# A change to a kernel

A Trainium2 kernel in Tile. Each change is traced through the code before it is run; then its result is given, and at the end why.

## The inputs

From the reference program:

~~~python
D_MODEL = 1024
BATCH = 1
SEQ = 256
DEPTH = 2
N_A_LAYERS = DEPTH // 2
N_B_LAYERS = DEPTH - N_A_LAYERS
EPS = 1e-6
D_RNN = D_MODEL
RG_HEADS = 4
RG_BLOCK = D_RNN // RG_HEADS
CONV_W = 4
RG_C = 8.0
HEAD_DIM = 128
N_HEADS = D_MODEL // HEAD_DIM
D_ATT = N_HEADS * HEAD_DIM
MOBA_BLOCK = 256
MOBA_TOPK = 3
Q_CHUNK = 16
NEG_INF = -1e30
kernel_name = 'hawk_moba_yoco_hybrid'
_drawn_inputs = setup_inputs
def setup_inputs(seed: int = 0) -> dict:
    key = jax.random.key(seed)
    ks = jax.random.split(key, 24)
    f32 = jnp.float32
    def nrm(k, shape, scale):
        return scale * jax.random.normal(k, shape, f32)
    a0 = jax.random.uniform(ks[12], (N_A_LAYERS, D_RNN), f32, 0.9, 0.999)
    s0 = a0 ** (1.0 / RG_C)
    return {
        'x': nrm(ks[0], (BATCH, SEQ, D_MODEL), 1.0),
        'c': nrm(ks[1], (BATCH, D_MODEL), 1.0),
        'mod_w': nrm(ks[2], (DEPTH, D_MODEL, 3 * D_MODEL), 0.5 * D_MODEL ** -0.5),
        'mod_b': nrm(ks[3], (DEPTH, 3 * D_MODEL), 0.02),
        'norm_g': 1.0 + nrm(ks[4], (DEPTH, D_MODEL), 0.02),
        'rg_w_in': nrm(ks[5], (N_A_LAYERS, D_MODEL, 2 * D_RNN), D_MODEL ** -0.5),
        'rg_conv_w': nrm(ks[6], (N_A_LAYERS, CONV_W, D_RNN), CONV_W ** -0.5),
        'rg_conv_b': nrm(ks[7], (N_A_LAYERS, D_RNN), 0.01),
        'rg_w_a': nrm(ks[8], (N_A_LAYERS, RG_HEADS, RG_BLOCK, RG_BLOCK), RG_BLOCK ** -0.5),
        'rg_b_a': nrm(ks[9], (N_A_LAYERS, D_RNN), 0.01),
        'rg_w_x': nrm(ks[10], (N_A_LAYERS, RG_HEADS, RG_BLOCK, RG_BLOCK), RG_BLOCK ** -0.5),
        'rg_b_x': nrm(ks[11], (N_A_LAYERS, D_RNN), 0.01),
        'rg_lambda': jnp.log(s0) - jnp.log1p(-s0),
        'rg_w_out': nrm(ks[13], (N_A_LAYERS, D_RNN, D_MODEL), D_RNN ** -0.5),
        'kv_norm_g': 1.0 + nrm(ks[14], (D_MODEL,), 0.02),
        'kv_mod_w': nrm(ks[15], (D_MODEL, 2 * D_MODEL), 0.5 * D_MODEL ** -0.5),
        'kv_mod_b': nrm(ks[16], (2 * D_MODEL,), 0.02),
        'w_kv': nrm(ks[17], (D_MODEL, 2 * D_ATT), D_MODEL ** -0.5),
        'att_w_in': nrm(ks[18], (N_B_LAYERS, D_MODEL, 2 * D_ATT), D_MODEL ** -0.5),
        'att_w_out': nrm(ks[19], (N_B_LAYERS, D_ATT, D_MODEL), D_ATT ** -0.5),
        'final_norm_g': 1.0 + nrm(ks[20], (D_MODEL,), 0.02),
    }
def setup_inputs(seed=0):
    import zlib
    import numpy as np
    out = dict(_drawn_inputs(seed))
    spreads = {}
    factors = {'norm_g': 8.0,
     'rg_conv_b': 7.406,
     'rg_b_a': 8.0,
     'rg_b_x': 8.0,
     'kv_norm_g': 8.0,
     'kv_mod_b': 8.0,
     'final_norm_g': 2.957}
    for name, (base, spread) in spreads.items():
        noise = np.random.default_rng([zlib.crc32(name.encode()), seed]).standard_normal(out[name].shape)
        drawn = base * np.exp(spread * noise) if base else spread * noise
        out[name] = jnp.asarray(drawn.astype(out[name].dtype))
    for name, factor in factors.items():
        out[name] = (out[name] * factor).astype(out[name].dtype)
    return out
~~~

## The kernel

This version passes the check below.

~~~python
import math
from contextlib import ExitStack
import concourse.bass as bass
import concourse.tile as tile
from concourse import mybir
from concourse.masks import make_identity
from concourse._compat import with_exitstack
F32 = mybir.dt.float32
F32R = mybir.dt.float32r
BF16 = mybir.dt.bfloat16
I32 = mybir.dt.int32
AF = mybir.ActivationFunctionType
ALU = mybir.AluOpType
AX = mybir.AxisListType
P = 128
D = 1024
KT = D // P
S = 256
ST = S // P
NH = 8
EPS = 1e-6
NEG = -1e30
NRAW = 11
NSPL = 3
NAHEAD = 2
NWARM = 30
MOD_ON_PE = {"m0", "mk", "g0"}
@with_exitstack
def kernel_body(ctx: ExitStack, tc: tile.TileContext, x, c, mod_w, mod_b, norm_g,
                       rg_w_in, rg_conv_w, rg_conv_b, rg_w_a, rg_b_a, rg_w_x, rg_b_x,
                       rg_lambda, rg_w_out, kv_norm_g, kv_mod_w, kv_mod_b, w_kv,
                       att_w_in, att_w_out, final_norm_g, out):
    nc = tc.nc
    V, A, PE, G = nc.vector, nc.scalar, nc.tensor, nc.gpsimd
    const = ctx.enter_context(tc.tile_pool(name="const", bufs=1))
    act = ctx.enter_context(tc.tile_pool(name="act", bufs=1))
    small = ctx.enter_context(tc.tile_pool(name="small", bufs=2))
    tmp = ctx.enter_context(tc.tile_pool(name="tmp", bufs=2))
    rawp = ctx.enter_context(tc.tile_pool(name="rawp", bufs=NRAW))
    splp = ctx.enter_context(tc.tile_pool(name="splp", bufs=NSPL))
    accp = ctx.enter_context(tc.tile_pool(name="accp", bufs=6, space=bass.MemoryType.PSUM))
    psp = ctx.enter_context(tc.tile_pool(name="psp", bufs=2, space=bass.MemoryType.PSUM))
    x, c, out = x[0], c[0], out[0]
    w_in, w_out = rg_w_in[0], rg_w_out[0]
    aw_in, aw_out = att_w_in[0], att_w_out[0]
    def rows(w, kt0, n):
        return w[kt0 * P:(kt0 + n) * P, :].rearrange("(k p) n -> p k n", p=P)
    def cols(w, c0, n):
        return w[:, c0:c0 + n].rearrange("(k p) n -> p k n", p=P)
    loads = []
    def want(name, shape, *src):
        loads.append((name, shape, src))
    def want_cols(nm, w, c0):
        for q in range(2):
            want(f"{nm}_{q}", [P, 4, 256], cols(w[q * 512:(q + 1) * 512], c0, 256))
    def want_rows(nm, w, k0=0, k1=KT):
        for k in range(k0, k1):
            want(f"{nm}_{k}", [P, D], w[k * P:(k + 1) * P, :])
    def want_pair(nm, w, i):
        want(f"{nm}_{i}", [P, 2, 512], rows(w, 2 * i, 2))
    for i in range(4):
        if i == 0:
            for k in range(2):
                want(f"m0h0_{k}", [P, KT, P], cols(mod_w[0], k * P, P))
                want(f"m0c0_{k}", [P, KT, P], cols(mod_w[0], D + k * P, P))
                want_rows("wu", w_in[:, 0:D], k, k + 1)
        else:
            want_cols(f"m0h{i}", mod_w[0], i * 256)
            want_cols(f"m0c{i}", mod_w[0], D + i * 256)
            want_rows("wu", w_in[:, 0:D], 2 * i, 2 * i + 2)
        want_pair("wga", w_in[:, D:D + 512], i)
    for j in range(2):
        want_cols(f"wg{2 + j}", w_in, D + (2 + j) * 256)
        for h in (2 * j, 2 * j + 1):
            want(f"wax{h}", [P, 4, 256], rg_w_a[0, h].rearrange("(k p) n -> p k n", p=P),
                 rg_w_x[0, h].rearrange("(k p) n -> p k n", p=P))
    want_rows("g0", mod_w[0][:, 2 * D:])
    for n in range(2):
        for q in range(4):
            want_pair(f"wo{n}", w_out[:, n * 512:(n + 1) * 512], q)
    for i in range(4):
        want_cols(f"mkh{i}", kv_mod_w, i * 256)
        want_cols(f"mkc{i}", kv_mod_w, D + i * 256)
        want_rows("wv", w_kv[:, D:], 2 * i, 2 * i + 2)
        want_pair("wka", w_kv[:, 0:512], i)
    for i in range(2, 4):
        want_cols(f"wk{i}", w_kv, i * 256)
    for i in range(4):
        want_cols(f"m1h{i}", mod_w[1], i * 256)
        want_cols(f"m1c{i}", mod_w[1], D + i * 256)
        want_rows("wgb", aw_in[:, D:], 2 * i, 2 * i + 2)
        want_pair("wqa", aw_in[:, 0:512], i)
    for i in range(2, 4):
        want_cols(f"wq{i}", aw_in, i * 256)
    want_rows("g1", mod_w[1][:, 2 * D:])
    for n in range(2):
        for q in range(4):
            want_pair(f"wo2{n}", aw_out[:, n * 512:(n + 1) * 512], q)
    index = {l[0]: i for i, l in enumerate(loads)}
    weights = [l[0] for l in loads if l[0][0] == "w"]
    windex = {n: i for i, n in enumerate(weights)}
    halves = {}
    got = {}
    def get(name):
        top = min(index[name] + NRAW, len(loads) - 1)
        while len(got) <= top:
            n, shape, src = loads[len(got)]
            t = rawp.tile(shape, F32, tag="raw", name=n)
            for i, sc in enumerate(src):
                nc.sync.dma_start(t if len(src) == 1 else t[:, 2 * i:2 * i + 2], sc)
            got[n] = t
        return got[name]
    def split_into(raw, hi, lo):
        A.copy(hi, raw)
        V.tensor_sub(lo, raw, hi.bitcast(F32))
    def wsplit(name):
        while len(halves) <= min(windex[name] + NAHEAD, len(weights) - 1):
            n = weights[len(halves)]
            t = get(n)
            shape = list(t.shape)
            hi = splp.tile(shape, F32R, tag="whi", name=n + "_hi")
            lo = splp.tile(shape, F32R, tag="wlo", name=n + "_lo")
            split_into(t, hi, lo)
            halves[n] = hi, lo
        return halves[name]
    def bank(name):
        return accp.tile([P, 512], F32, tag="acc", name=name)
    def pbank(name):
        return psp.tile([P, 512], F32, tag="ps", name=name)
    def mm3(o, ah, al, mh, ml, start, stop):
        PE.matmul(o, ah, mh, start=start, stop=False, skip_group_check=True)
        PE.matmul(o, ah, ml, start=False, stop=False, skip_group_check=True)
        PE.matmul(o, al, mh, start=False, stop=stop, skip_group_check=True)
    def gemm_T(banks, wh, wl, hh, hl, kt):
        for m in range(2 * len(banks)):
            gemm_m(banks, m, wh, wl, hh, hl, kt)
    def gemm_m(banks, m, wh, wl, hh, hl, kt):
        sl = slice(m * P, (m + 1) * P)
        mm3(banks[m // 2][:, (m % 2) * S:(m % 2 + 1) * S], wh[:, sl], wl[:, sl], hh[:, kt], hl[:, kt],
            kt == 0 and m % 2 == 0, kt == KT - 1)
    def proj_cols(name, hh, hl):
        b = bank("pj_" + name)
        for q in range(2):
            wh, wl = wsplit(f"{name}_{q}")
            for k in range(4):
                gemm_T([b], wh[:, k], wl[:, k], hh, hl, 4 * q + k)
        return b
    def pair_T(banks, name, hh, hl, i):
        wh, wl = wsplit(f"{name}_{i}")
        for k in range(2):
            gemm_T(banks, wh[:, k], wl[:, k], hh, hl, 2 * i + k)
    c8 = const.tile([KT, P], F32, name="c8")
    nc.sync.dma_start(c8, c.rearrange("(k p) -> k p", p=P))
    xr = act.tile([P, ST, D], F32, tag="xr", name="xr", bufs=2)
    for s in range(ST):
        nc.sync.dma_start(xr[:, s], x[s * P:(s + 1) * P, :])
    ones = const.tile([P, P], F32, name="ones")
    V.memset(ones, 1.0)
    ident = const.tile([P, P], F32, name="ident")
    make_identity(nc, ident)
    wm = pbank("warm")
    def warm(n):
        for _ in range(n):
            PE.matmul(wm[:, 0:P], ones, ones, start=True, stop=True)
    warm(7)
    maskf = const.tile([P, P], F32, name="maskf")
    G.memset(maskf, 0.0)
    G.affine_select(maskf, maskf, pattern=[[-1, P]], compare_op=ALU.is_ge, fill=NEG, base=0, channel_multiplier=1)
    pa = const.tile([64, P], F32, name="pa")
    pb = const.tile([88, P], F32, name="pb")
    G.dma_start(pa[0:48], mod_b.rearrange("l (k p) -> (l k) p", p=P))
    G.dma_start(pa[48:64], norm_g.rearrange("l (k p) -> (l k) p", p=P))
    G.dma_start(pb[0:32], rg_conv_w[0].rearrange("j (k p) -> (j k) p", p=P))
    for i, t in enumerate((rg_conv_b, rg_b_a, rg_b_x, rg_lambda)):
        G.dma_start(pb[32 + 8 * i:40 + 8 * i], t[0].rearrange("(k p) -> k p", p=P))
    G.dma_start(pb[64:72], kv_norm_g.rearrange("(k p) -> k p", p=P))
    G.dma_start(pb[72:88], kv_mod_b.rearrange("(k p) -> k p", p=P))
    sela = const.tile([P, 1], F32, name="sela")
    V.memset(sela, 0.0)
    selb = const.tile([P, 2, P], F32, name="selb")
    V.memset(selb, 0.0)
    for j in range(4):
        V.memset(sela[32 * j:32 * j + 1, :], 1.0)
        V.memset(selb[32 * j:32 * j + 1, j // 2], 1.0)
    pt = pbank("pt_c")
    PE.transpose(pt[:, 0:KT], c8, ident[0:KT, 0:KT])
    cT = const.tile([P, KT], F32, name="cT")
    V.tensor_copy(cT, pt[:, 0:KT])
    th = small.tile([P, KT], F32, name="cth")
    A.activation(th, cT, AF.Tanh, scale=0.5)
    V.scalar_tensor_tensor(th, th, 1.0, cT, ALU.add, ALU.mult)
    csT = const.tile([P, KT], F32, name="csT")
    V.tensor_scalar(csT, th, 0.5, None, ALU.mult)
    csB = const.tile([P, KT, 32], F32, name="csB")
    V.tensor_copy(csB, csT.unsqueeze(2).broadcast_to([P, KT, 32]))
    warm(NWARM)
    def rstd_of(ss, nm):
        n = ss.shape[-1]
        v = small.tile([P, n], F32, tag="rv", name="rv_" + nm)
        V.tensor_scalar(v, ss, 1.0 / D, EPS, ALU.mult, ALU.add)
        y = small.tile([P, n], F32, tag="ry", name="ry_" + nm)
        V.tensor_scalar(y.bitcast(I32), v.bitcast(I32), -0.5, float(0x5f3759df), ALU.mult, ALU.add)
        nv = small.tile([P, n], F32, tag="rn", name="rn_" + nm)
        V.tensor_scalar(nv, v, -0.5, None, ALU.mult)
        t = small.tile([P, n], F32, tag="rt", name="rt_" + nm)
        for _ in range(3):
            V.tensor_mul(t, y, y)
            V.tensor_mul(t, t, nv)
            V.scalar_tensor_tensor(y, t, 1.5, y, ALU.add, ALU.mult)
        return y
    def sumsq(row, ss, nm):
        sq = tmp.tile([P, D], F32, tag="xn", name="sq_" + nm, bufs=2)
        A.activation(sq, row, AF.Square, accum_out=ss)
    def norm_T(row, rstd, xnT, s, nm):
        xn = tmp.tile([P, D], F32, tag="xn", name="xn_" + nm, bufs=2)
        V.tensor_scalar(xn, row, rstd, None, ALU.mult)
        for q in range(2):
            ps = pbank(f"tp_{nm}{q}")
            for k in range(4):
                PE.transpose(ps[:, k * P:(k + 1) * P], xn[:, (4 * q + k) * P:(4 * q + k + 1) * P], ident)
            A.copy(xnT[:, 4 * q:4 * q + 4, s * P:(s + 1) * P], ps.rearrange("p (k n) -> p k n", n=P))
    def mod_part(nm, tag, parts):
        n = parts[0][0][0].shape[-1]
        part = tmp.tile([P, 2 * n], F32, tag="part", name=f"part{tag}")
        if nm in MOD_ON_PE:
            gv = pbank(f"gv{tag}")
            for w in range(2):
                for kt, (t, j) in enumerate(parts[w]):
                    q = kt % 4
                    PE.matmul(gv[32 * q:32 * q + 32, w * n:w * n + n], csB[:, kt, :], t[:, j, :],
                              start=(kt < 4), stop=(kt >= 4), tile_position=(0, 32 * q), skip_group_check=True)
            A.copy(part, gv[:, 0:2 * n])
            return part, sela
        for w in range(2):
            acc = part[:, w * n:w * n + n]
            for kt, (t, j) in enumerate(parts[w]):
                if kt == 0:
                    A.activation(acc, t[:, j], AF.Identity, scale=csT[:, 0:1])
                else:
                    V.scalar_tensor_tensor(acc, t[:, j], csT[:, kt:kt + 1], acc, ALU.mult, ALU.add)
        return part, ones[:, 0:1]
    def mod_h(nm, k0, n, parts, xnT, hi, lo, gain, bias1, bias):
        tag = f"{nm}{k0}"
        part, sv = mod_part(nm, tag, parts)
        cp = pbank(f"mc_{tag}")
        for k in range(2 * n):
            PE.matmul(cp[:, k:k + 1], part[:, k * P:(k + 1) * P], sv, start=True, stop=True, skip_group_check=True)
        sl = slice(k0, k0 + n)
        sh = small.tile([P, 2], F32, tag="sh", name=f"sh{tag}")
        gg = small.tile([P, 2], F32, tag="gg", name=f"gg{tag}")
        V.tensor_add(gg[:, 0:n], cp[:, n:2 * n], bias1[:, sl])
        V.tensor_mul(gg[:, 0:n], gg[:, 0:n], gain[:, sl])
        V.tensor_add(sh[:, 0:n], cp[:, 0:n], bias[:, sl])
        for k in range(n):
            hr = tmp.tile([P, S], F32, tag="hr", name=f"hr{tag}{k}", bufs=4)
            A.activation(hr, xnT[:, k0 + k], AF.Identity, bias=sh[:, k:k + 1], scale=gg[:, k:k + 1])
            split_into(hr, hi[:, k0 + k], lo[:, k0 + k])
    def mod_pair(nm, i, *args):
        parts = [[(get(f"{nm}{w}{i}_{r}"), j) for r in range(2) for j in range(4)] for w in "hc"]
        mod_h(nm, 2 * i, 2, parts, *args)
    def mod_one(nm, i, k, *args):
        parts = [[(get(f"{nm}{w}{i}_{k}"), j) for j in range(KT)] for w in "hc"]
        mod_h(nm, 2 * i + k, 1, parts, *args)
    def mod_gate(nm, src):
        gb = act.tile([P, D], F32, tag="gateB", name="gate_" + nm)
        row = const.tile([1, D], F32, tag="row", name="row_" + nm)
        G.dma_start(row, src)
        G.partition_broadcast(gb, row)
        if nm in MOD_ON_PE:
            gv = pbank("gv" + nm)
            for i in range(4):
                for k in range(2):
                    t = get(f"{nm}_{2 * i + k}")
                    for n in range(2):
                        j = 2 * n + k
                        PE.matmul(gv[32 * j:32 * j + 32, :], csB[:, 2 * i + k, :], t[:, n * 512:(n + 1) * 512],
                                  start=(i == 0), stop=(i == 3), tile_position=(0, 32 * j), skip_group_check=True)
            part = tmp.tile([P, 512], F32, tag="part", name="part" + nm)
            A.copy(part, gv)
            args = [(selb[:, n], part) for n in range(2)]
        else:
            acc = tmp.tile([P, D], F32, tag="rr", name="macc" + nm, bufs=1)
            for kt in range(KT):
                t = get(f"{nm}_{kt}")
                if kt == 0:
                    A.activation(acc, t, AF.Identity, scale=csT[:, 0:1])
                else:
                    V.scalar_tensor_tensor(acc, t, csT[:, kt:kt + 1], acc, ALU.mult, ALU.add)
            args = [(ones, acc[:, n * 512:(n + 1) * 512]) for n in range(2)]
        for n in range(2):
            ps = pbank(f"gt{nm}{n}")
            PE.matmul(ps, *args[n], start=True, stop=True)
            V.tensor_add(gb[:, n * 512:(n + 1) * 512], ps, gb[:, n * 512:(n + 1) * 512])
        return gb
    xnT = act.tile([P, KT, S], F32, tag="xnT", name="xnT0")
    ssx = small.tile([P, ST], F32, name="ssx")
    for s in range(ST):
        sumsq(xr[:, s], ssx[:, s:s + 1], f"a{s}")
    get("m0h0_0")
    rstd = rstd_of(ssx, "a")
    for s in range(ST):
        norm_T(xr[:, s], rstd[:, s:s + 1], xnT, s, f"a{s}")
        warm(3)
    pt = pbank("pt_a")
    PE.transpose(pt[:, 0:64], pa, ident[0:64, 0:64])
    paT = const.tile([P, 64], F32, name="paT")
    V.tensor_copy(paT, pt[:, 0:64])
    modbT = paT[:, 0:48].rearrange("p (l w k) -> p l w k", l=2, w=3)
    normT = paT[:, 48:64].rearrange("p (l k) -> p l k", l=2)
    b1T = const.tile([P, 2, KT], F32, name="b1T")
    V.tensor_scalar(b1T, modbT[:, :, 1, :], 1.0, None, ALU.add)
    h0_h = act.tile([P, KT, S], F32R, tag="hAh", name="h0_hi")
    h0_l = act.tile([P, KT, S], F32R, tag="hAl", name="h0_lo")
    ub = [bank(f"u{i}") for i in range(4)]
    gb = [bank(f"ga{i}") for i in range(2)]
    args0 = (xnT, h0_h, h0_l, normT[:, 0], b1T[:, 0], modbT[:, 0, 0])
    def u_rows(*kts):
        w = [wsplit(f"wu_{kt}") for kt in kts]
        for m in range(KT):
            for kt, (wh, wl) in zip(kts, w):
                gemm_m(ub, m, wh, wl, h0_h, h0_l, kt)
    mod_one("m0", 0, 0, *args0)
    mod_one("m0", 0, 1, *args0)
    u_rows(0)
    mod_pair("m0", 1, *args0)
    u_rows(1)
    pair_T(gb, "wga", h0_h, h0_l, 0)
    pt = pbank("pt_b")
    PE.transpose(pt[:, 0:88], pb, ident[0:88, 0:88])
    pbT = const.tile([P, 88], F32, name="pbT")
    V.tensor_copy(pbT, pt[:, 0:88])
    cwT = pbT[:, 0:32].rearrange("p (j k) -> p j k", j=4)
    cbT = pbT[:, 32:40]
    baT = pbT[:, 40:48]
    hbx = const.tile([P, KT], F32, name="hbx")
    V.tensor_scalar(hbx, pbT[:, 48:56], 0.5, None, ALU.mult)
    lamT = pbT[:, 56:64]
    kvnT = pbT[:, 64:72]
    kvbT = pbT[:, 72:88].rearrange("p (w k) -> p w k", w=2)
    kvb1T = const.tile([P, KT], F32, name="kvb1T")
    V.tensor_scalar(kvb1T, kvbT[:, 1], 1.0, None, ALU.add)
    nl = const.tile([P, KT], F32, name="nl")
    V.tensor_scalar(nl, lamT, -1.0, None, ALU.mult)
    na = const.tile([P, KT], F32, name="na")
    V.tensor_tensor(na, lamT, nl, ALU.min)
    ee = const.tile([P, KT], F32, name="ee")
    A.activation(ee, na, AF.Exp)
    uu = const.tile([P, KT], F32, name="uu")
    V.tensor_scalar(uu, ee, 1.0, None, ALU.add)
    ln = const.tile([P, KT], F32, name="ln")
    A.activation(ln, uu, AF.Ln)
    um = const.tile([P, KT], F32, name="um")
    V.tensor_scalar(um, uu, -1.0, None, ALU.add)
    V.tensor_sub(um, ee, um)
    ur = const.tile([P, KT], F32, name="ur")
    V.reciprocal(ur, uu)
    V.tensor_mul(um, um, ur)
    V.tensor_add(um, um, ln)
    sp = const.tile([P, KT], F32, name="sp")
    V.scalar_tensor_tensor(sp, nl, 0.0, um, ALU.max, ALU.add)
    p4 = const.tile([P, KT], F32, name="p4")
    n8 = const.tile([P, KT], F32, name="n8")
    V.tensor_scalar(p4, sp, 4.0, None, ALU.mult)
    V.tensor_scalar(n8, sp, -8.0, None, ALU.mult)
    for i in range(1, 4):
        if i < 3:
            mod_pair("m0", i + 1, *args0)
        if i < 3:
            u_rows(2 * i)
            u_rows(2 * i + 1)
        else:
            u_rows(6, 7)
        pair_T(gb, "wga", h0_h, h0_l, i)
    last = []
    def table(i):
        if last:
            tc.add_manual_dep(i.ins, last[0].ins.name, mybir.DependencyInfo(
                mybir.DependencyClass.NoSync, mybir.DependencyReason.DATA), reason="function tables")
        last[:] = [i]
    def silu2(b, sgt, i):
        tg = tmp.tile([P, 512], F32, tag="tg", name=f"tg_{b.name}")
        A.activation(tg, b, AF.Tanh, scale=0.5)
        V.scalar_tensor_tensor(sgt[:, 2 * i:2 * i + 2].rearrange("p k s -> p (k s)"), tg, 1.0, b, ALU.add, ALU.mult)
    sg = act.tile([P, KT, S], F32, tag="sg", name="sg0")
    uc = act.tile([P, KT, S], F32, tag="uc", name="uc")
    for i in range(2):
        silu2(gb[i], sg, i)
    def conv(m):
        u = ub[m // 2][:, (m % 2) * S:(m % 2 + 1) * S]
        A.activation(uc[:, m], u, AF.Identity, bias=cbT[:, m:m + 1], scale=cwT[:, 3, m:m + 1])
        for sft in range(1, 4):
            V.scalar_tensor_tensor(uc[:, m, sft:], u[:, 0:S - sft], cwT[:, 3 - sft, m:m + 1], uc[:, m, sft:],
                                   ALU.mult, ALU.add)
    for m in range(KT):
        conv(m)
    y_h = act.tile([P, KT, S], F32R, tag="yh", name="y0_hi")
    y_l = act.tile([P, KT, S], F32R, tag="yl", name="y0_lo")
    wg = act.tile([P, KT, S], F32, tag="xr", name="wgx", bufs=2)
    for j in range(2):
        silu2(proj_cols(f"wg{2 + j}", h0_h, h0_l), sg, 2 + j)
        aq = act.tile([P, 8, S], F32, tag=("vr", "kT")[j], name=f"aq{j}")
        ag, qg = aq[:, 0:4], aq[:, 4:8]
        rr = tmp.tile([P, 4, S], F32, tag="rr", name=f"rr{j}", bufs=1)
        js = slice(4 * j, 4 * j + 4)
        for h in range(2):
            d0 = 4 * j + 2 * h
            uh = tmp.tile([P, 2, S], F32R, tag="uh", name=f"uh{d0}")
            ul = tmp.tile([P, 2, S], F32R, tag="ul", name=f"ul{d0}")
            split_into(uc[:, d0:d0 + 2], uh, ul)
            wh, wl = wsplit(f"wax{2 * j + h}")
            pr = bank(f"pa{d0}")
            px = bank(f"px{d0}")
            for w, b in ((0, pr), (2, px)):
                for k in range(2):
                    for m in range(2):
                        sl = slice(m * P, (m + 1) * P)
                        mm3(b[:, m * S:(m + 1) * S], wh[:, w + k, sl], wl[:, w + k, sl], uh[:, k], ul[:, k],
                            k == 0 and m == 0, k == 1)
            tx = tmp.tile([P, 2, S], F32, tag="tg", name=f"tx{d0}")
            for m in range(2):
                dd = slice(d0 + m, d0 + m + 1)
                table(A.activation(rr[:, 2 * h + m], pr[:, m * S:(m + 1) * S], AF.Sigmoid, bias=baT[:, dd]))
            for m in range(2):
                dd = slice(d0 + m, d0 + m + 1)
                table(A.activation(tx[:, m], px[:, m * S:(m + 1) * S], AF.Tanh, bias=hbx[:, dd], scale=0.5))
            V.scalar_tensor_tensor(wg[:, d0:d0 + 2], tx, 1.0, uc[:, d0:d0 + 2], ALU.add, ALU.mult)
        for m in range(4):
            dd = slice(4 * j + m, 4 * j + m + 1)
            table(A.activation(ag[:, m], rr[:, m], AF.Exp, scale=n8[:, dd]))
            table(A.activation(rr[:, m], rr[:, m], AF.Tanh, scale=p4[:, dd]))
        table(A.activation(qg, rr, AF.Sqrt, scale=0.0625))
        V.scalar_tensor_tensor(wg[:, js], ag, 1.0, wg[:, js], ALU.add, ALU.mult)
        V.tensor_mul(wg[:, js], qg, wg[:, js])
        for m in range(4):
            V.tensor_tensor_scan(qg[:, m], ag[:, m], wg[:, 4 * j + m], 0.0, ALU.mult, ALU.add)
        for i in (2 * j, 2 * j + 1):
            sl = slice(2 * i, 2 * i + 2)
            V.tensor_mul(sg[:, sl], qg[:, 2 * i - 4 * j:2 * i - 4 * j + 2], sg[:, sl])
            split_into(sg[:, sl], y_h[:, sl], y_l[:, sl])
    def out_rows(name, hh, hl, done):
        for n in range(2):
            w = {}
            bs = [bank(f"r_{name}{n}{s}") for s in range(ST)]
            order = [(kt, s) for kt in range(KT) for s in range(ST)]
            if n == 1:
                order = [(kt, s) for kt in range(4) for s in range(ST)]
                order += [(kt, s) for s in range(ST) for kt in range(4, KT)]
            for kt, s in order:
                q = kt // 2
                if q not in w:
                    w[q] = wsplit(f"{name}{n}_{q}")
                wh, wl = w[q]
                sl = slice(s * P, (s + 1) * P)
                PE.matmul(bs[s], hh[:, kt, sl], wh[:, kt % 2], start=(kt == 0), stop=False)
                PE.matmul(bs[s], hh[:, kt, sl], wl[:, kt % 2], start=False, stop=False)
                PE.matmul(bs[s], hl[:, kt, sl], wh[:, kt % 2], start=False, stop=(kt == KT - 1))
                if kt == KT - 1:
                    done(n, s, bs[s])
    def resid(gate, src, dst):
        def f(n, s, b):
            sl = slice(n * 512, (n + 1) * 512)
            V.tensor_mul(dst[:, s, sl], b, gate[:, sl])
            V.tensor_add(dst[:, s, sl], dst[:, s, sl], src[:, s, sl])
        return f
    gate0 = mod_gate("g0", mod_b[0:1, 2 * D:3 * D])
    x1 = act.tile([P, ST, D], F32, tag="xr", name="x1", bufs=2)
    out_rows("wo", y_h, y_l, resid(gate0, xr, x1))
    x1T = act.tile([P, KT, S], F32, tag="xnT", name="x1T")
    for s in range(ST):
        ssx = small.tile([P, 1], F32, tag="ss", name=f"ss_b{s}")
        sumsq(x1[:, s], ssx, f"b{s}")
        norm_T(x1[:, s], rstd_of(ssx, f"b{s}"), x1T, s, f"b{s}")
    hk_h = act.tile([P, KT, S], F32R, tag="yh", name="hk_hi")
    hk_l = act.tile([P, KT, S], F32R, tag="yl", name="hk_lo")
    vr = act.tile([P, ST, D], F32, tag="vr", name="vr")
    kT = act.tile([P, NH, S], F32, tag="kT", name="kT")
    def modk(i):
        mod_pair("mk", i, x1T, hk_h, hk_l, kvnT, kvb1T, kvbT[:, 0])
    def copy2(dst, i, b):
        A.copy(dst[:, 2 * i:2 * i + 2].rearrange("p k s -> p (k s)"), b)
    vb = [[bank(f"v{s}{n}") for n in range(2)] for s in range(ST)]
    kb = [bank(f"k{i}") for i in range(2)]
    modk(0)
    for i in range(4):
        if i < 3:
            modk(i + 1)
        for kt in (2 * i, 2 * i + 1):
            wh, wl = wsplit(f"wv_{kt}")
            for s in range(ST):
                ss = slice(s * P, (s + 1) * P)
                for n in range(2):
                    ns = slice(n * 512, (n + 1) * 512)
                    mm3(vb[s][n], hk_h[:, kt, ss], hk_l[:, kt, ss], wh[:, ns], wl[:, ns], kt == 0, kt == KT - 1)
        pair_T(kb, "wka", hk_h, hk_l, i)
    for i in range(2):
        copy2(kT, i, kb[i])
    for s in range(ST):
        for n in range(2):
            A.copy(vr[:, s, n * 512:(n + 1) * 512], vb[s][n])
    for i in range(2, 4):
        copy2(kT, i, proj_cols(f"wk{i}", hk_h, hk_l))
    h1_h = act.tile([P, KT, S], F32R, tag="hAh", name="h1_hi")
    h1_l = act.tile([P, KT, S], F32R, tag="hAl", name="h1_lo")
    sg2 = act.tile([P, KT, S], F32, tag="sg", name="sg2")
    qT = act.tile([P, NH, S], F32, tag="uc", name="qT")
    def mod1(i):
        mod_pair("m1", i, x1T, h1_h, h1_l, normT[:, 1], b1T[:, 1], modbT[:, 1, 0])
    gb = [bank(f"g2{i}") for i in range(4)]
    qb = [bank(f"q{i}") for i in range(2)]
    mod1(0)
    for i in range(4):
        if i < 3:
            mod1(i + 1)
        for kt in (2 * i, 2 * i + 1):
            wh, wl = wsplit(f"wgb_{kt}")
            gemm_T(gb, wh, wl, h1_h, h1_l, kt)
        pair_T(qb, "wqa", h1_h, h1_l, i)
    for i in range(2):
        copy2(qT, i, qb[i])
    for i in range(4):
        silu2(gb[i], sg2, i)
    o_h = act.tile([P, KT, S], F32R, tag="yh", name="o_hi")
    o_l = act.tile([P, KT, S], F32R, tag="yl", name="o_lo")
    scale = 1.0 / math.sqrt(P)
    identb = const.tile([P, P], BF16, name="identb")
    V.tensor_copy(identb, ident)
    maskb = const.tile([P, P], BF16, name="maskb")
    V.tensor_copy(maskb, maskf)
    def attend(h):
        sc = pbank(f"sc{h}")
        PE.matmul(sc[:, 0:P], identb, maskb, start=True, stop=False, skip_group_check=True)
        PE.matmul(sc[:, 2 * P:3 * P], identb, maskb, start=False, stop=False, skip_group_check=True)
        PE.matmul(sc[:, 0:P], qT[:, h, 0:P], kT[:, h, 0:P], start=False, stop=False, skip_group_check=True)
        PE.matmul(sc[:, P:3 * P], qT[:, h, P:S], kT[:, h, :], start=False, stop=True, skip_group_check=True)
        mx = small.tile([P, 2], F32, tag="mx", name=f"mx{h}")
        V.reduce_max(mx[:, 0:1], sc[:, 0:P], axis=AX.X)
        V.reduce_max(mx[:, 1:2], sc[:, P:3 * P], axis=AX.X)
        V.tensor_scalar(mx, mx, -scale, None, ALU.mult)
        pr = tmp.tile([P, 3 * P], F32, tag="uh", name=f"prob{h}")
        sm = small.tile([P, 2], F32, tag="sm", name=f"sm{h}")
        A.activation(pr[:, 0:P], sc[:, 0:P], AF.Exp, bias=mx[:, 0:1], scale=scale, accum_out=sm[:, 0:1])
        A.activation(pr[:, P:], sc[:, P:3 * P], AF.Exp, bias=mx[:, 1:2], scale=scale, accum_out=sm[:, 1:2])
        V.reciprocal(sm, sm)
        A.activation(pr[:, 0:P], pr[:, 0:P], AF.Identity, scale=sm[:, 0:1])
        A.activation(pr[:, P:], pr[:, P:], AF.Identity, scale=sm[:, 1:2])
        pp = pbank(f"pp{h}")
        for t in range(3):
            PE.transpose(pp[:, t * P:(t + 1) * P], pr[:, t * P:(t + 1) * P], ident)
        pT = tmp.tile([P, 3 * P], F32, tag="ul", name=f"pT{h}")
        A.copy(pT, pp[:, 0:3 * P])
        oT = pbank(f"oT{h}")
        hs = slice(h * P, (h + 1) * P)
        PE.matmul(oT[:, 0:S], vr[:, 0, hs], pT[:, 0:S], start=True, stop=False, skip_group_check=True)
        PE.matmul(oT[:, P:S], vr[:, 1, hs], pT[:, S:], start=False, stop=True, skip_group_check=True)
        V.scalar_tensor_tensor(sg2[:, h], oT[:, 0:S], 0.5, sg2[:, h], ALU.mult, ALU.mult)
        split_into(sg2[:, h], o_h[:, h], o_l[:, h])
    for i in range(2):
        attend(2 * i)
        attend(2 * i + 1)
        copy2(qT, 2 + i, proj_cols(f"wq{2 + i}", h1_h, h1_l))
    for h in range(4, 8):
        attend(h)
    gate1 = mod_gate("g1", mod_b[1:2, 2 * D:3 * D])
    fgB = tmp.tile([P, D], F32, tag="a2", name="fgB", bufs=1)
    row = const.tile([1, D], F32, tag="row", name="row_f")
    G.dma_start(row, final_norm_g.rearrange("(o n) -> o n", o=1))
    G.partition_broadcast(fgB, row)
    x2 = act.tile([P, ST, D], F32, tag="xr", name="x2", bufs=2)
    r2 = resid(gate1, x1, x2)
    def fin(n, s, b):
        r2(n, s, b)
        if n == 1:
            ssx = small.tile([P, 1], F32, tag="ss", name=f"ss_f{s}")
            sumsq(x2[:, s], ssx, f"f{s}")
            rstd = rstd_of(ssx, f"f{s}")
            ot = tmp.tile([P, D], F32, tag="xn", name=f"ot{s}", bufs=2)
            V.scalar_tensor_tensor(ot, x2[:, s], rstd, fgB, ALU.mult, ALU.mult)
            nc.sync.dma_start(out[s * P:(s + 1) * P, :], ot)
    out_rows("wo2", o_h, o_l, fin)
_INS = ['x', 'c', 'mod_w', 'mod_b', 'norm_g', 'rg_w_in', 'rg_conv_w', 'rg_conv_b', 'rg_w_a',
        'rg_b_a', 'rg_w_x', 'rg_b_x', 'rg_lambda', 'rg_w_out', 'kv_norm_g', 'kv_mod_w',
        'kv_mod_b', 'w_kv', 'att_w_in', 'att_w_out', 'final_norm_g']
_OUTS = [((1, 256, 1024), 'float32')]
def kernel(**inputs):
    import numpy as _np
    import concourse.bacc as _bacc
    import concourse.tile as _tile
    from concourse import mybir as _mybir
    from concourse.bass_utils import run_bass_kernel_spmd as _run
    nc = _bacc.Bacc("TRN2", target_bir_lowering=False, num_devices=1)
    arrays, args = {}, []
    for name in _INS:
        a = _np.ascontiguousarray(inputs[name])
        arrays[f"in_{name}_dram"] = a
        args.append(nc.dram_tensor(f"in_{name}_dram", a.shape, _mybir.dt.from_np(a.dtype), kind="ExternalInput").ap())
    for i, (shape, dtype) in enumerate(_OUTS):
        dt = _mybir.dt.from_np(_np.dtype(dtype))
        args.append(nc.dram_tensor(f"out_{i}_dram", shape, dt, kind="ExternalOutput").ap())
    with _tile.TileContext(nc) as tc:
        kernel_body(tc, *args)
    r = _run(nc, [arrays], core_ids=[0])
    got = tuple(r.results[0][f"out_{i}_dram"] for i in range(len(_OUTS)))
    return got[0]
~~~

## The check

Each version is built for the chip and then run in the instruction-level simulator with its race detector on. The run must end, and the outputs must be finite and agree with the reference within bounds. A version can fail by a data race, a semaphore race, a deadlock, NaN or inf, wrong values, a read of memory that it has not written, or a refusal by the build. The simulator fills memory that was never written with NaN and refuses most reads of bytes that still belong to an earlier tile. Tile gives a tile its slot at its first write; tiles of one tag take their slots in the order in which the code first writes them, while other ready work may be reordered; a deadlock over slots is found when the kernel is built.

## Change 1, to the kernel above

~~~diff
--- before.py
+++ after.py
@@ -25,21 +25,226 @@
 NAHEAD = 2
 NWARM = 30
 MOD_ON_PE = {"m0", "mk", "g0"}
+class Plan:
+    SETS = {AF.Exp: "e", AF.Tanh: "es", AF.Sigmoid: "s", AF.Sqrt: "q", AF.Ln: "l"}
+    def __init__(self, nc, tc):
+        self.nc, self.tc = nc, tc
+        self.ops, self.slots, self.tiles = [], {}, {}
+    def engine(self, name):
+        return _Recorder(self, name, getattr(self.nc, name))
+    def pool(self, pool, bufs):
+        return _Pool(self, pool, bufs)
+    @staticmethod
+    def _region(ap):
+        t = ap.tensor
+        dims = ap.ap
+        step, p0 = dims[0][0], ap.start_partition()
+        lo = ap.offset - p0 * step if step else ap.offset
+        hi = lo + sum(abs(s) * (n - 1) for s, n in dims[1:]) + 1
+        if ap.space == bass.MemoryType.PSUM:
+            lo, hi, p0, p1 = 0, 1, 0, P
+        else:
+            p1 = p0 + dims[0][1]
+        return t.name, p0, p1, lo, hi
+    def record(self, eng, fn, args, kw, call):
+        outs = [kw.get("out", args[0] if args else None)]
+        if kw.get("accum_out") is not None:
+            outs.append(kw["accum_out"])
+        ins = [v for v in list(args) + list(kw.values()) if isinstance(v, bass.AP) and not any(v is o for o in outs)]
+        sb = lambda aps: [self._region(a) for a in aps if a.tensor.name in self.tiles]
+        self.ops.append(dict(i=len(self.ops), eng=eng, fn=fn, call=call, w=sb(outs), r=sb(ins),
+                             cost=self._cost(eng, fn, outs[0], ins, args, kw),
+                             sets=self.SETS.get(kw.get("func", args[2] if fn == "activation" else None), "")))
+    @staticmethod
+    def _free(ap):
+        return math.prod(ap.shape[1:])
+    def _cost(self, eng, fn, out, ins, args, kw):
+        psum = any(a.space == bass.MemoryType.PSUM for a in ins)
+        if fn == "dma_start":
+            return 50 if eng == "sync" else 1000
+        if eng == "tensor":
+            if fn == "transpose":
+                return 56
+            n = self._free(out)
+            if ins[-1].dtype != F32:
+                return max(25, n / 2.4 + 2.5)
+            return max(50, n / 0.6 + 5) / (4 if kw.get("tile_position") else 1)
+        n = self._free(ins[0]) if ins else self._free(out)
+        if eng == "scalar":
+            ptr = sum(isinstance(kw.get(k), bass.AP) for k in ("bias", "scale"))
+            return n / 1.2 + (52 if psum else 93) + 95 * ptr + (104 if "accum_out" in kw else 0)
+        if eng == "gpsimd":
+            return 100 + 2.1 * n
+        fast = not psum and fn in ("tensor_scalar", "tensor_copy", "memset")
+        return n / (1.92 if fast else 0.96) + 70 + (60 if psum else 0)
+    def _edges(self):
+        hist, users = {}, {}
+        for o in self.ops:
+            o["pre"] = pre = {}
+            for acc, reg in [(1, r) for r in o["w"]] + [(0, r) for r in o["r"]]:
+                name, p0, p1, lo, hi = reg
+                h = hist.setdefault(name, [])
+                for j, jw, jr in h:
+                    if (acc or jw) and j != o["i"] and jr[0] < p1 and p0 < jr[1] and jr[2] < hi and lo < jr[3]:
+                        pre[j] = 1
+                h.append((o["i"], acc, (p0, p1, lo, hi)))
+                users.setdefault(name, set()).add(o["i"])
+                if acc:
+                    h[:] = [e for e in h if e[0] == o["i"] or not (
+                        p0 <= e[2][0] and e[2][1] <= p1 and lo <= e[2][2] and e[2][3] <= hi)]
+        for s in self.slots.values():
+            for a, b in zip(s["names"], s["names"][s["bufs"]:]):
+                for v in users[b]:
+                    if not users[b] & self.ops[v]["pre"].keys():
+                        self.ops[v]["pre"].update(dict.fromkeys(users[a], 1))
+    LAT = 150
+    def _lat(self, a, b):
+        if a["fn"] == "dma_start":
+            return 2100 + 1456
+        if a["eng"] == b["eng"]:
+            return 0 if a["eng"] in ("tensor", "sync") else 60
+        return self.LAT
+    def order(self):
+        self._edges()
+        ops = self.ops
+        n = len(ops)
+        succ = [[] for _ in ops]
+        for o in ops:
+            for j in o["pre"]:
+                succ[j].append(o["i"])
+        prev = {}
+        for o in ops:
+            if o["eng"] in ("sync", "gpsimd", "tensor"):
+                if o["eng"] in prev:
+                    succ[prev[o["eng"]]].append(o["i"])
+                    if o["eng"] != "tensor":
+                        o["pre"].setdefault(prev[o["eng"]], 0)
+                    else:
+                        o["chain"] = prev["tensor"]
+                prev[o["eng"]] = o["i"]
+        tail = [0.0] * n
+        deg = [0] * n
+        for i in range(n):
+            for j in succ[i]:
+                deg[j] += 1
+        topo = [i for i in range(n) if not deg[i]]
+        for i in topo:
+            for j in succ[i]:
+                deg[j] -= 1
+                if not deg[j]:
+                    topo.append(j)
+        assert len(topo) == n, [(ops[i]["fn"], ops[i]["w"]) for i in range(n) if deg[i]][:20]
+        for i in reversed(topo):
+            o = ops[i]
+            t = 0
+            for j in succ[i]:
+                real = i in ops[j]["pre"] and ops[j]["pre"][i]
+                if o["fn"] == "dma_start" and not real:
+                    gap = 1456
+                else:
+                    gap = o["cost"] + (self._lat(o, ops[j]) if real else 0)
+                t = max(t, tail[j] + gap)
+            tail[i] = t if succ[i] else o["cost"]
+        left = [len(o["pre"]) for o in ops]
+        free = {e: 0.0 for e in ("tensor", "vector", "scalar", "gpsimd", "sync")}
+        ready = {e: [] for e in free}
+        at = [0.0] * n
+        start, fin = [None] * n, [0.0] * n
+        queue, cur = 0.0, "e"
+        for o in ops:
+            if not left[o["i"]]:
+                ready[o["eng"]].append(o["i"])
+        done = 0
+        while done < n:
+            best = None
+            for e, rs in ready.items():
+                if not rs:
+                    continue
+                ests = [(max(free[e], at[i]), i) for i in rs]
+                t0 = min(t for t, _ in ests)
+                if e == "tensor":
+                    i = min(i for t, i in ests if t <= t0 + self.WAIT)
+                elif e in ("sync", "gpsimd"):
+                    i = min(i for _, i in ests)
+                else:
+                    def key(ti):
+                        t, i = ti
+                        k = tail[i] - (t - t0)
+                        if e == "scalar" and ops[i]["sets"] and cur not in ops[i]["sets"]:
+                            k -= self.SWITCH
+                        return -k, i
+                    i = min((x for x in ests if x[0] <= t0 + self.WAIT), key=key)[1]
+                t = max(free[e], at[i])
+                if best is None or t < best[0]:
+                    best = t, e, i
+            t, e, i = best
+            o = ops[i]
+            ready[e].remove(i)
+            if o["sets"] and cur not in o["sets"]:
+                cur = o["sets"][0]
+                free[e] = max(free[e], t) + 1280
+                t = free[e]
+            start[i] = t
+            fin[i] = t + o["cost"]
+            free[e] = fin[i]
+            if o["fn"] == "dma_start" and e == "sync":
+                queue = max(queue, t + 1100) + 1456
+                fin[i] = queue
+                free[e] = t + 450
+            done += 1
+            for j in succ[i]:
+                if i in ops[j]["pre"]:
+                    if ops[j]["pre"][i]:
+                        lat = 1000 if o["fn"] == "dma_start" else self._lat(o, ops[j])
+                        at[j] = max(at[j], fin[i] + lat)
+                    else:
+                        at[j] = max(at[j], start[i])
+                    left[j] -= 1
+                    if not left[j]:
+                        ready[ops[j]["eng"]].append(j)
+        self.span = max(fin)
+        return sorted(range(n), key=lambda i: (start[i], i))
+    WAIT, SWITCH = 300, 4000
+    def issue(self):
+        with self.tc.manual_schedule():
+            for i in self.order():
+                self.ops[i]["call"]()
+class _Recorder:
+    def __init__(self, plan, name, eng):
+        self.plan, self.name, self.eng = plan, name, eng
+    def __getattr__(self, fn):
+        f = getattr(self.eng, fn)
+        def call(*args, **kw):
+            self.plan.record(self.name, fn, args, kw, lambda: f(*args, **kw))
+        return call
+class _Pool:
+    def __init__(self, plan, pool, bufs):
+        self.plan, self.p, self.bufs = plan, pool, bufs
+    def tile(self, shape, dtype, name, tag=None, bufs=None):
+        bufs = bufs or self.bufs
+        t = self.p.tile(shape, dtype, name=name, tag=tag or name, bufs=bufs)
+        key = (id(self.p), tag or name)
+        s = self.plan.slots.setdefault(key, dict(bufs=bufs, names=[]))
+        assert s["bufs"] == bufs, (tag, name)
+        self.plan.tiles[t.tensor.name] = (key, len(s["names"]))
+        s["names"].append(t.tensor.name)
+        return t
 @with_exitstack
 def kernel_body(ctx: ExitStack, tc: tile.TileContext, x, c, mod_w, mod_b, norm_g,
                        rg_w_in, rg_conv_w, rg_conv_b, rg_w_a, rg_b_a, rg_w_x, rg_b_x,
                        rg_lambda, rg_w_out, kv_norm_g, kv_mod_w, kv_mod_b, w_kv,
                        att_w_in, att_w_out, final_norm_g, out):
     nc = tc.nc
-    V, A, PE, G = nc.vector, nc.scalar, nc.tensor, nc.gpsimd
-    const = ctx.enter_context(tc.tile_pool(name="const", bufs=1))
-    act = ctx.enter_context(tc.tile_pool(name="act", bufs=1))
-    small = ctx.enter_context(tc.tile_pool(name="small", bufs=2))
-    tmp = ctx.enter_context(tc.tile_pool(name="tmp", bufs=2))
-    rawp = ctx.enter_context(tc.tile_pool(name="rawp", bufs=NRAW))
-    splp = ctx.enter_context(tc.tile_pool(name="splp", bufs=NSPL))
-    accp = ctx.enter_context(tc.tile_pool(name="accp", bufs=6, space=bass.MemoryType.PSUM))
-    psp = ctx.enter_context(tc.tile_pool(name="psp", bufs=2, space=bass.MemoryType.PSUM))
+    plan = Plan(nc, tc)
+    V, A, PE, G, SP = (plan.engine(e) for e in ("vector", "scalar", "tensor", "gpsimd", "sync"))
+    const = plan.pool(ctx.enter_context(tc.tile_pool(name="const", bufs=1)), 1)
+    act = plan.pool(ctx.enter_context(tc.tile_pool(name="act", bufs=1)), 1)
+    small = plan.pool(ctx.enter_context(tc.tile_pool(name="small", bufs=2)), 2)
+    tmp = plan.pool(ctx.enter_context(tc.tile_pool(name="tmp", bufs=2)), 2)
+    rawp = plan.pool(ctx.enter_context(tc.tile_pool(name="rawp", bufs=NRAW)), NRAW)
+    splp = plan.pool(ctx.enter_context(tc.tile_pool(name="splp", bufs=NSPL)), NSPL)
+    accp = plan.pool(ctx.enter_context(tc.tile_pool(name="accp", bufs=6, space=bass.MemoryType.PSUM)), 6)
+    psp = plan.pool(ctx.enter_context(tc.tile_pool(name="psp", bufs=2, space=bass.MemoryType.PSUM)), 2)
     x, c, out = x[0], c[0], out[0]
     w_in, w_out = rg_w_in[0], rg_w_out[0]
     aw_in, aw_out = att_w_in[0], att_w_out[0]
@@ -105,9 +310,9 @@
         top = min(index[name] + NRAW, len(loads) - 1)
         while len(got) <= top:
             n, shape, src = loads[len(got)]
-            t = rawp.tile(shape, F32, tag="raw", name=n)
+            t = rawp.tile(shape, F32, tag="raw", name=n, bufs=NRAW)
             for i, sc in enumerate(src):
-                nc.sync.dma_start(t if len(src) == 1 else t[:, 2 * i:2 * i + 2], sc)
+                SP.dma_start(t if len(src) == 1 else t[:, 2 * i:2 * i + 2], sc)
             got[n] = t
         return got[name]
     def split_into(raw, hi, lo):
@@ -118,15 +323,15 @@
             n = weights[len(halves)]
             t = get(n)
             shape = list(t.shape)
-            hi = splp.tile(shape, F32R, tag="whi", name=n + "_hi")
-            lo = splp.tile(shape, F32R, tag="wlo", name=n + "_lo")
+            hi = splp.tile(shape, F32R, tag="whi", name=n + "_hi", bufs=NSPL)
+            lo = splp.tile(shape, F32R, tag="wlo", name=n + "_lo", bufs=NSPL)
             split_into(t, hi, lo)
             halves[n] = hi, lo
         return halves[name]
     def bank(name):
-        return accp.tile([P, 512], F32, tag="acc", name=name)
+        return accp.tile([P, 512], F32, tag="acc", name=name, bufs=6)
     def pbank(name):
-        return psp.tile([P, 512], F32, tag="ps", name=name)
+        return psp.tile([P, 512], F32, tag="ps", name=name, bufs=2)
     def mm3(o, ah, al, mh, ml, start, stop):
         PE.matmul(o, ah, mh, start=start, stop=False, skip_group_check=True)
         PE.matmul(o, ah, ml, start=False, stop=False, skip_group_check=True)
@@ -150,16 +355,18 @@
         for k in range(2):
             gemm_T(banks, wh[:, k], wl[:, k], hh, hl, 2 * i + k)
     c8 = const.tile([KT, P], F32, name="c8")
-    nc.sync.dma_start(c8, c.rearrange("(k p) -> k p", p=P))
+    SP.dma_start(c8, c.rearrange("(k p) -> k p", p=P))
+    wg = act.tile([P, KT, S], F32, tag="xr", name="wgx", bufs=2)
     xr = act.tile([P, ST, D], F32, tag="xr", name="xr", bufs=2)
     for s in range(ST):
-        nc.sync.dma_start(xr[:, s], x[s * P:(s + 1) * P, :])
+        SP.dma_start(xr[:, s], x[s * P:(s + 1) * P, :])
     ones = const.tile([P, P], F32, name="ones")
     V.memset(ones, 1.0)
     ident = const.tile([P, P], F32, name="ident")
-    make_identity(nc, ident)
-    wm = pbank("warm")
+    G.memset(ident, 0.0)
+    G.affine_select(ident, ident, pattern=[[-1, P]], compare_op=ALU.not_equal, fill=1.0, base=0, channel_multiplier=1)
     def warm(n):
+        wm = pbank("warm")
         for _ in range(n):
             PE.matmul(wm[:, 0:P], ones, ones, start=True, stop=True)
     warm(7)
@@ -371,12 +578,6 @@
         else:
             u_rows(6, 7)
         pair_T(gb, "wga", h0_h, h0_l, i)
-    last = []
-    def table(i):
-        if last:
-            tc.add_manual_dep(i.ins, last[0].ins.name, mybir.DependencyInfo(
-                mybir.DependencyClass.NoSync, mybir.DependencyReason.DATA), reason="function tables")
-        last[:] = [i]
     def silu2(b, sgt, i):
         tg = tmp.tile([P, 512], F32, tag="tg", name=f"tg_{b.name}")
         A.activation(tg, b, AF.Tanh, scale=0.5)
@@ -395,7 +596,6 @@
         conv(m)
     y_h = act.tile([P, KT, S], F32R, tag="yh", name="y0_hi")
     y_l = act.tile([P, KT, S], F32R, tag="yl", name="y0_lo")
-    wg = act.tile([P, KT, S], F32, tag="xr", name="wgx", bufs=2)
     for j in range(2):
         silu2(proj_cols(f"wg{2 + j}", h0_h, h0_l), sg, 2 + j)
         aq = act.tile([P, 8, S], F32, tag=("vr", "kT")[j], name=f"aq{j}")
@@ -419,16 +619,16 @@
             tx = tmp.tile([P, 2, S], F32, tag="tg", name=f"tx{d0}")
             for m in range(2):
                 dd = slice(d0 + m, d0 + m + 1)
-                table(A.activation(rr[:, 2 * h + m], pr[:, m * S:(m + 1) * S], AF.Sigmoid, bias=baT[:, dd]))
+                A.activation(rr[:, 2 * h + m], pr[:, m * S:(m + 1) * S], AF.Sigmoid, bias=baT[:, dd])
             for m in range(2):
                 dd = slice(d0 + m, d0 + m + 1)
-                table(A.activation(tx[:, m], px[:, m * S:(m + 1) * S], AF.Tanh, bias=hbx[:, dd], scale=0.5))
+                A.activation(tx[:, m], px[:, m * S:(m + 1) * S], AF.Tanh, bias=hbx[:, dd], scale=0.5)
             V.scalar_tensor_tensor(wg[:, d0:d0 + 2], tx, 1.0, uc[:, d0:d0 + 2], ALU.add, ALU.mult)
         for m in range(4):
             dd = slice(4 * j + m, 4 * j + m + 1)
-            table(A.activation(ag[:, m], rr[:, m], AF.Exp, scale=n8[:, dd]))
-            table(A.activation(rr[:, m], rr[:, m], AF.Tanh, scale=p4[:, dd]))
-        table(A.activation(qg, rr, AF.Sqrt, scale=0.0625))
+            A.activation(ag[:, m], rr[:, m], AF.Exp, scale=n8[:, dd])
+            A.activation(rr[:, m], rr[:, m], AF.Tanh, scale=p4[:, dd])
+        A.activation(qg, rr, AF.Sqrt, scale=0.0625)
         V.scalar_tensor_tensor(wg[:, js], ag, 1.0, wg[:, js], ALU.add, ALU.mult)
         V.tensor_mul(wg[:, js], qg, wg[:, js])
         for m in range(4):
@@ -575,8 +775,9 @@
             rstd = rstd_of(ssx, f"f{s}")
             ot = tmp.tile([P, D], F32, tag="xn", name=f"ot{s}", bufs=2)
             V.scalar_tensor_tensor(ot, x2[:, s], rstd, fgB, ALU.mult, ALU.mult)
-            nc.sync.dma_start(out[s * P:(s + 1) * P, :], ot)
+            SP.dma_start(out[s * P:(s + 1) * P, :], ot)
     out_rows("wo2", o_h, o_l, fin)
+    plan.issue()
 _INS = ['x', 'c', 'mod_w', 'mod_b', 'norm_g', 'rg_w_in', 'rg_conv_w', 'rg_conv_b', 'rg_w_a',
         'rg_b_a', 'rg_w_x', 'rg_b_x', 'rg_lambda', 'rg_w_out', 'kv_norm_g', 'kv_mod_w',
         'kv_mod_b', 'w_kv', 'att_w_in', 'att_w_out', 'final_norm_g']
~~~

### Trace

1. Hunks in order.
 - Class `Plan`, with `_Recorder` and `_Pool`: engine calls are recorded, edges and times computed, and calls replayed under `tc.manual_schedule()`.
 - Engine handles and all eight pools are wrapped; depths stay const 1, act 1, small 2, tmp 2, raw 11, spl 3, acc 6, ps 2.
 - `nc.sync.dma_start` becomes `SP.dma_start` for raw loads, `c8`, `xr` and the output.
 - `wgx` (tag "xr", 2 slots) is asked for before `xr`.
 - `make_identity` becomes a memset and an `affine_select`; `warm` takes a new PSUM bank per call.
 - `table` and its manual dependencies go; `plan.issue()` ends the body.

2. Identity. `G.memset(ident, 0.0)` is followed by `affine_select(... pattern=[[-1, P]], compare_op=ALU.not_equal, fill=1.0, base=0, channel_multiplier=1)`. The expression is p - j: where nonzero the 0 is kept, on the diagonal 1.0 is written. Both operands are SBUF, legal for GpSimd. In-place use drops the input by `v is o`, but the write region still gives the edge to the memset. Correct.

3. Does the recorder see every operand? `outs` is the first argument plus `accum_out`; `ins` is every other AP in args or keywords, so `bias=`, `scale=` and positional scalars such as `csT[:, kt:kt+1]` are caught. `partition_broadcast(gb, row)` and `dma_start(row, src)` have the output first. DRAM names are outside `self.tiles`, but DRAM is only read, except for two disjoint output stores. The filter relies on `bitcast` keeping the tensor's name (`hi.bitcast(F32)`, `y.bitcast(I32)`) and on a tile being an AP; those lines are not printed. The closure `lambda: f(*args, **kw)` binds per call, so late binding is no problem.

4. Regions. For `pa[48:64]` the row step is 128, p0 = 48, offset 6144, so lo = 0, hi = 128, partitions 48 to 64. For `uc[:, m, sft:]` with m = 2, sft = 1, lo = 513, hi = 768. Strided views become bounding ranges, which only adds edges. PSUM collapses to one region per bank tile, so accumulation order inside a bank is kept; `first_mm` clearing over a whole bank, as the Trainium skill's PSUM page describes, stays within that ordering.

5. Can history pruning lose an edge? A write removes only entries it fully covers, after having taken edges to them; later accesses reach them through the write. An op that writes then reads its own region excludes itself by `j != o["i"]`. Nothing is lost.

6. Slot edges: `zip(s["names"], s["names"][s["bufs"]:])`. For "raw", load 11 waits for all users of load 0, load 12 for those of load 1. Every user of b with no earlier user of b in `pre` gets the edges. All other users of b descend from those. Hence at most `bufs` tiles of a tag are live in replay.

7. Does the "xr" tag make a cycle? Names in call order: wgx, xr, x1, x2. x1 waits for wgx's users, the phase before `out_rows("wo", ...)`. x2 waits for xr's users, the last being `tensor_add` into x1. With xr listed first, x1 would have waited for the add that reads xr and writes x1; the moved line avoids this. In replay xr is first written first and wgx second, and two slots serve both.

8. Raw look-ahead. Around g0: wax3, eight g0 tiles, wo0_0, wo0_1. `wsplit("wax3")` also splits wo0_1, at distance 10 from wax3. Load wo0_1 needs the users of the tile 11 before, namely wax2, whose split does not depend on it. In the middle: wka_i looks ahead over four mod tiles to wv_{2i+3}, distance 6. At the end, wq3_1 has g1's eight and two wo2 tiles: distance 10. No cycle through SP order.

9. Split slots. `u_rows(6, 7)` calls wsplit(wu_7), which reaches two further, the last on wu_6's slot. That split waits for wu_6's matmuls, recorded afterwards; those matmuls need only wu_6 and wu_7. `out_rows` with n = 1 keeps q = 2 and q = 3 alive together: two of three slots. Closed.

10. PSUM. "acc": u0..u3, ga0, ga1, then pj_wg2 on u0, pa0 on u1, px0 on u2, pa2 on u3; each waits for conv or silu reads recorded earlier. "ps": warm, pt_c, warm, tp_a00, tp_a01, warm, and so on, each predecessor complete earlier in the recording. Would repeated name "warm" merge histories? The first and third entries share a slot; one shared name would make warm wait for itself, and the topological assert would stop the build. The printed lines leave it to Tile whether tensor names are made unique; since loop tiles may default to one variable name, uniqueness is the likelier reading.

11. Tensor order. `succ` holds the program chain for the topological pass, but `pre` does not, so matmuls of different banks may swap. Same-bank writes keep their edges, operand reads too. The LDWEIGHTS pull-ahead concerns no data without a wait.

12. Replay order: `sorted(... (start[i], i))`. For an edge of value 1, start of the successor is at least `fin[i]`, later than start[i]. For value 0 (SP, gpsimd chains) it follows `free[e]`. A reader is never replayed before its writer, and semaphores still come from Tile, which traces each replayed call. Pools leave scope only after `plan.issue()`.

13. Table ordering removed. The Trainium skill's ScalarE page says the load before each activation is placed by the back end, so order affects only time.

14. Keys and checks. `assert s["bufs"] == bufs` holds: "xn" 2, "rr" 1, "xr" 2, "hr" 4, "part" 2. `users[a]` exists for all tiles, each being written. `SETS.get(None, "")` serves copies. `_cost` for a memset has no inputs and uses the output; for warm matmuls `ins[-1]` is `ones`.

15. Weighing: no cycle, lost edge or illegal operand appears. What remains are unprinted traits of the builder: name uniqueness, bitcast names, `start_partition` on unplaced tiles. The riskiest access is x1's first write into the slot of wgx, closed by the slot edge plus the early `wgx` line. A pass is forecast; the next likeliest result would be a stop in the build.

Verdict before the run: it passes the check (chance of passing: 77 in 100).

### Result

The version read memory that it had not written, or went out of bounds.

~~~text
RuntimeError: Attempt to read data for sbuf tensor y0_lo_244 (id: 144) accessed memory that's uninitialized
~~~

## Trying a fix

The message says that bytes of `y0_lo_244` were read before anything wrote them. Its writer is the `tensor_sub` in `split_into`; its reader is the third matmul of each group in `out_rows`. That matmul also depends on the second matmul, which precedes it on the engine and in its bank. `order` enters this edge in `succ` once from `pre`, and again through the changed line `succ[prev[o["eng"]]].append(o["i"])`. `left` counts it once, but the scheduling loop subtracts twice. With matmul, `y_l` writer and weight writer outstanding, `left` is 3; the matmul takes 2 and the weight 1, so the reader is ready without its `y_l` writer. The repair must count each predecessor once. Guarding the append serves tensor, sync and gpsimd together.

~~~diff
--- before.py
+++ after.py
@@ -117,5 +117,6 @@
             if o["eng"] in ("sync", "gpsimd", "tensor"):
                 if o["eng"] in prev:
-                    succ[prev[o["eng"]]].append(o["i"])
+                    if prev[o["eng"]] not in o["pre"]:
+                        succ[prev[o["eng"]]].append(o["i"])
                     if o["eng"] != "tensor":
                         o["pre"].setdefault(prev[o["eng"]], 0)
~~~

Each entry of `pre` now has exactly one entry in `succ`, so `left` reaches zero only after every real predecessor is placed. The program chain still stands in `succ` where no data edge exists, so the topological pass is unchanged in reach. No tile or byte is added. The new, correct replay order differs widely from the failing one and may show a slot-order or Tile release problem that the early read hid. That risk is moderate; a pass is more likely. Chance of passing: 85 in 100.

The patched version passed the check.

The run confirms that counting each predecessor once is enough for the check; the patched version was not run on a chip. It does not show which `kt` the failing matmul had. The patch cures the fault: it adds no dependence and only stops a second decrement for the same one. It gives up no part of the change, and the guarded append is the only printed place that could enter a predecessor twice.

## Why change 1 failed

The rule comes from the scheduler's code: a count of remaining predecessors is sound only if each predecessor lowers it the same number of times as it was counted, which for `left` is once. An instruction whose queue neighbour is also a real dependence is otherwise released one predecessor early, unless that neighbour is the last of its predecessors to be scheduled.

Before the change Tile took these instructions in code order, with the write ahead of the read. `issue()` replays them by computed start, and a read replayed first has no earlier write for Tile to order it after. A chip would be harmed too (not run): the matmul would take stale SBUF bytes.

The trace in hindsight. Step 12 went wrong: "For an edge of value 1, start of the successor is at least `fin[i]`". That holds only if `left` reaches zero after the last predecessor, and no step counted its decrements. Step 11 says that `succ` holds the chain "but `pre` does not"; that is true where there is no data edge, but for consecutive matmuls into one bank `pre` already holds that neighbour. Its "operand reads too" was therefore not secured in the replay.

Setting `left = [len(o["pre"]) for o in ops]` beside the two `succ` appends and the single `left[j] -= 1` for one accumulating matmul would have shown more decrements than predecessors. The topological assert relied on for absence of cycles could not show it, because `deg` counts duplicates on both sides.

Step 12's conclusion "A reader is never replayed before its writer" falls with it. Step 6's "Hence at most `bufs` tiles of a tag are live in replay" rests on the same count and was not secured in the failing version either. Step 15's "no cycle, lost edge or illegal operand appears" speaks of the `pre` sets, not of their use. Step 10's doubt over repeated names was no fault: the message prints a suffixed name, and the patched version passed with `warm` still repeated.

To carry over. When a change adds its own list scheduler, check for an instruction with both a data edge and a queue edge from one predecessor that the successor list and the remaining-predecessor count hold it the same number of times.
